# A change to a kernel

A Trainium2 kernel in raw Bass. Each change is traced through the code before it is run; then its result is given, and at the end why.

## The inputs

From the reference program:

~~~python
D_MODEL = 1024
BATCH = 1
SEQ = 128
DEPTH = 2
DEC_BATCH = 1
DEC_SEQ = 256
PAST_LEN = 128
GRID_W = 64
RW_HEADS = 4
RW_N = 64
RW_W = RW_HEADS * RW_N
RW_LORA_W = 64
RW_LORA_A = 64
RW_LORA_G = 128
RW_DIR = RW_LORA_W + RW_LORA_A + RW_LORA_G
RW_IN = 3 * RW_W + 2 * RW_DIR
RW_GN_EPS = 64e-5
GLA_HEADS = 4
GLA_DK = 32
GLA_DV = 64
GLA_QK = GLA_HEADS * GLA_DK
GLA_W = GLA_HEADS * GLA_DV
GLA_LORA = 16
GLA_DIR = GLA_LORA + GLA_W
GLA_IN = 2 * GLA_QK + GLA_W + 2 * GLA_DIR
GLA_TAU = 16.0
GLA_CHUNK = 64
DIFF_HEADS = 4
DIFF_D = 64
DIFF_W = DIFF_HEADS * 2 * DIFF_D
DIFF_IN = 3 * DIFF_W
Q_BLOCK = 128
ROPE_BASE = 10000.0
MIX_W = RW_W + GLA_W + DIFF_W
IN_W = RW_IN + GLA_IN + DIFF_IN
D_FF = 2816
N_MOD = 9
LN_EPS = 1e-5
NORM_EPS = 1e-6
ALPHA = (2 * DEPTH) ** 0.25
BETA = (8 * DEPTH) ** -0.25
F32 = jnp.float32
kernel_name = 'hybrid_rwkv7_gla_diffattn_dit_step'
~~~

The reference program's inputs, by name, type and shape:

~~~text
x_prompt: float32 [1, 128, 1024]
x_sample: float32 [1, 256, 1024]
state_rwkv: float32 [1, 2, 2, 4, 64, 64]
state_gla: float32 [1, 2, 2, 4, 32, 64]
cache_diff_k: float32 [1, 2, 128, 4, 128]
cache_diff_v: float32 [1, 2, 128, 4, 128]
c: float32 [1, 1024]
c_ctx: float32 [1024]
w_ada: float32 [2, 1024, 9216]
b_ada: float32 [2, 9216]
ln_g: float32 [2, 3, 1024]
ln_b: float32 [2, 3, 1024]
ffn_w_gate: float32 [2, 2, 1024, 2816]
ffn_w_up: float32 [2, 2, 1024, 2816]
ffn_w_down: float32 [2, 2, 2816, 1024]
w_in: float32 [2, 1024, 3872]
w_out: float32 [2, 1024, 1024]
rw_mu: float32 [2, 2, 1280]
rw_k_k: float32 [2, 256]
rw_k_a: float32 [2, 256]
rw_w0: float32 [2, 2, 256]
rw_w_up: float32 [2, 2, 64, 256]
rw_a0: float32 [2, 2, 256]
rw_a_up: float32 [2, 2, 64, 256]
rw_g_up: float32 [2, 2, 128, 256]
rw_r_k: float32 [2, 2, 4, 64]
rw_gn_g: float32 [2, 2, 256]
rw_gn_b: float32 [2, 2, 256]
gla_a_up: float32 [2, 2, 16, 128]
gla_a_b: float32 [2, 2, 128]
gla_gn_g: float32 [2, 64]
diff_lam: float32 [2, 4, 64]
diff_gn_g: float32 [2, 128]
~~~

## The kernel

This version passes the check below. Parts that the changes do not touch are left out, as marked.

~~~python
import math
from contextlib import ExitStack
import numpy as np
import concourse.bass as bass
from concourse import mybir
F32 = mybir.dt.float32
I32 = mybir.dt.int32
FR = mybir.dt.float32r
ALU = mybir.AluOpType
ACT = mybir.ActivationFunctionType
AX = mybir.AxisListType.X
P = 128
# ... lines 13 to 15 left out
GROUPS = 3
TOK = GROUPS * P
# ... lines 18 to 23 left out
RW_W = 256
# ... lines 25 to 28 left out
GLA_DK = 32
GLA_LORA = 16
GLA_TAU = 16.0
# ... lines 32 to 36 left out
LN_EPS = 1e-5
NORM_EPS = 1e-6
RW_GN_EPS = 64e-5
DECAY = -math.exp(-0.5)
CHUNK = 64
WPAD = TOK + 3
WIN = slice(1, WPAD - 1)
GLA_HALVES = (64, 32, 16)
GLA_BASE = 16
GLA_CLAMP = 80.0
# ... lines 47 to 61 left out
def pcol(g):
    return 1 + P * g + (g > 0)
# ... lines 64 to 135 left out
class Line:
    def __init__(self, eng, sem):
        self.eng, self.sem, self.n = eng, sem, 0
    def step(self, ins):
        ins.then_inc(self.sem, 1)
        self.n += 1
    def settle(self):
        self.eng.wait_ge(self.sem, self.n)
    def link(self, ins):
        self.step(ins)
        self.settle()
# ... lines 147 to 157 left out
def trunk_kernel(nc, x_in, c_in, consts, weights, w_ad, par_in, ln_in, row_in, bgate_in, rw_state_in, gla_state_in,
                 kc_in, vc_in, y_out, rw_out, gla_out, k_out, v_out, dumps=None):
    with ExitStack() as ctx:
        def sb(name, shape):
            return ctx.enter_context(nc.sbuf_tensor(name, shape, F32))
        every = []
        def sem(name, lasting=False):
            s = ctx.enter_context(nc.semaphore(name))
            if not lasting:
                every.append(s)
            return s
        ps = [ctx.enter_context(nc.psum_tensor(f"bank{i}", [P, 512], F32)) for i in range(8)]
# ... lines 170 to 190 left out
        def con(name):
            return const[:, CONST[name]]
        ident = con("ident")
# ... lines 194 to 227 left out
        psh = put(10 * WPAD).rearrange("p (i t) -> p i t", i=10)
# ... lines 229 to 238 left out
        praw = put(10 * WPAD).rearrange("p (i t) -> p i t", i=10)
# ... lines 240 to 255 left out
        gz = put(2 * TOK).rearrange("p (d t) -> p d t", d=2)
        ge = put(2 * TOK).rearrange("p (d t) -> p d t", d=2)
# ... lines 258 to 272 left out
        kr = put(2 * 2 * 2 * WPAD).rearrange("p (d i s t) -> p d i s t", d=2, i=2, s=2)
        be = put(2 * 2 * WPAD).rearrange("p (d i t) -> p d i t", d=2, i=2)
        kh = put(2 * 2 * WPAD).rearrange("p (d i t) -> p d i t", d=2, i=2)
        vt = put(GROUPS * RW_W).rearrange("p (g n) -> p g n", g=GROUPS)
# ... lines 277 to 280 left out
        def wide():
            return put(2 * WPAD).rearrange("p (i t) -> p i t", i=2)
        pp, kk, kn, rkd = wide(), wide(), wide(), wide()
        put.at = 0
        sw, sa, cs = wide(), wide(), wide()
# ... lines 286 to 292 left out
        put.at = ffn_mark + 2 * WPAD
# ... lines 294 to 296 left out
        assert put.at <= ffn_mark + 10 * WPAD
# ... lines 298 to 309 left out
        assert put.at <= ffn_mark + 10 * WPAD
# ... lines 311 to 319 left out
        att_max = small[:, 20:24].rearrange("p (b c) -> p b c", b=2)
        att_r = small[:, 24:28].rearrange("p (b c) -> p b c", b=2)
        att_sum = small[:, 28:52].rearrange("p (u c) -> p u c", c=2)
        diff_ss = small[:, 52:64]
        gla_ss = small[:, 64:88]
        gn_mean = small[:, 88:112]
        gn_var = small[:, 112:136]
        bonus = small[:, 136:160]
        diff_gn = lnrow[:, 1, 0:P]
        eps_col = sb("eps_col", [P, 1])
        arrived = [sem(f"arrived{s}") for s in range(RING)]
        used = sem("used")
        x_loaded = sem("x_loaded", True)
        y_stored = sem("y_stored", True)
        par_loaded = sem("par_loaded", True)
        lnrow_loaded = sem("lnrow_loaded", True)
        gate_bias_loaded = sem("gate_bias_loaded", True)
        meeting = sem("meeting")
# ... lines 338 to 407 left out
        rw_loaded = sem("rw_loaded", True)
        gla_silu = sem("gla_silu")
        gla_var = sem("gla_var")
        gla_std = sem("gla_std")
        squares = sem("squares")
# ... lines 413 to 418 stand in the diff
        lora_mm = sem("lora_mm")
        rates_ready = sem("rates_ready")
        cum_ready = sem("cum_ready")
        decay_exp = sem("decay_exp")
        decay_used = sem("decay_used")
# ... lines 424 to 478 left out
        with nc.Block() as block:
            @block.scalar
            def _(sc):
                sc.dma_start(silu_c[:, :, :], c_in).then_inc(x_loaded, 16)
                sc.dma_start(const[:, :], consts).then_inc(x_loaded, 16)
                sc.dma_start(x[:, :, :], x_in).then_inc(x_loaded, 16)
                sc.wait_ge(x_loaded, 16 * FIRST_DMAS)
                sc.activation(silu_c[:, :, :], silu_c[:, :, :], ACT.Silu)
            @block.vector
            def _(ve):
                ve.memset(eps_col[:, :], LN_EPS)
        with nc.Fori(0, DEPTH) as l:
            with nc.Block() as block:
                @block.sync
                def _(sp):
                    rounds = N_CHUNKS // RING
                    def load(n, slot):
                        sp.dma_start(ring[:, slot, :], weights[l, n]).then_inc(arrived[slot], 16)
                    for s in range(RING):
# ... lines 498 to 506 left out
                def _(pe):
                    def chunk(n, turn=0):
                        pe.wait_ge(arrived[n % RING], 16 * (n // RING + 1) + 16 * turn)
                    def modulation(j):
# ... lines 511 to 524 left out
                        for i in range(16):
                            if i % 4 == 0:
                                pe.wait_ge(mod_row_ready, 4 * j + i // 4 + 1)
                            mm = pe.matmul(ps[6][:, 2 * i:2 * i + 2], mod_row[0:2, i * P:i * P + P], ident[0:2, 0:2],
# ... lines 529 to 537 left out
                    def turn_x(j):
                        for k in range(KT):
# ... lines 540 to 542 left out
                            for g in range(GROUPS):
                                if k == 0 and j > 0:
                                    pe.wait_ge(x_ready, GROUPS * (j - 1) + g + 1)
                                mm = pe.transpose(bank[:, g * P:g * P + P], x[:, g, k * P:k * P + P], ident)
# ... lines 547 to 653 left out
                    def attention():
                        for u in range(8):
                            src = (qd if u < 4 else kd)[:, u % 4, P:TOK]
                            pe.matmul(ps[u][:, 0:LAT], con("rope_rot"), src, start=True, stop=True).then_inc(rope_mm, 1)
# ... lines 658 to 671 left out
                        def turn(u):
# ... lines 673 to 675 left out
                            for b in range(1 if u < HEADS else 3):
                                mm = pe.transpose(ps[6][:, b * P:b * P + P], att[:, u % 2, b * P:b * P + P], ident)
# ... lines 678 to 695 left out
                    def gla():
# ... lines 697 to 712 left out
                        for d in range(2):
                            for g in range(GROUPS):
                                mm = pe.transpose(ps[6 + d][:, g * P:g * P + P], g_kl[:, d, g * P:g * P + P], ident)
                            mm.then_inc(gla_keys_mm, 1)
                        pe.wait_ge(gla_keysT, 2)
                        for i in range(GROUPS):
                            for d in range(2):
# ... lines 720 to 733 left out
                                                   skip_group_check=True)
                                mm.then_inc(gla_out_mm, 1)
                                if i < 2:
                                    if i == 1:
                                        pe.wait_ge(gla_state, d + 1)
# ... lines 739 to 756 stand in the diff
                                    mm = pe.matmul(ps[4 * d + 2 * i + part][:, 0:WPAD - 2],
                                                   rw_up[lo:lo + 64, d, i * P:i * P + P],
                                                   psh[lo:lo + 64, 8 + d, WIN], start=True, stop=True)
                            mm.then_inc(lora_mm, 1)
                        for d in range(2):
                            pe.wait_ge(bonus_in, d + 1)
                            for g in range(GROUPS):
                                for i in range(2):
                                    mm = pe.matmul(ps[4 * d][:, 4 * g:4 * g + 4], rkd[:, i, pcol(g):pcol(g) + P],
                                                   r_k[:, d, i, :], start=(i == 0), stop=(i == 1))
                            mm.then_inc(bonus_mm, 1)
                    def rwkv_units():
                        for i in range(GROUPS):
                            for d in range(2):
                                t = slice(pcol(ORDER[d][i]), pcol(ORDER[d][i]) + P)
# ... lines 772 to 780 left out
                            for d in range(2):
                                t = slice(pcol(ORDER[d][i]), pcol(ORDER[d][i]) + P)
# ... lines 783 to 787 left out
                                for hp in range(2):
                                    pe.transpose(ps[4 * d + 3][:, hp * P:hp * P + P], be[:, d, hp, t], ident)
                                    mm = pe.transpose(ps[4 * d + 3][:, 256 + hp * P:256 + hp * P + P], kh[:, d, hp, t], ident)
# ... lines 791 to 809 left out
                            for d in range(2):
                                g = ORDER[d][i]
                                pe.wait_ge(inv_ready, 2 * (RW_LEVELS * i + RW_LEVELS - 1) + d + 1)
                                for h in range(HEADS):
                                    v = vt[:, g, 64 * h:64 * h + 64]
# ... lines 815 to 818 left out
                            for s in range(2):
                                for d in range(2):
                                    lo = 64 * (s if d == 0 else 1 - s)
                                    t = slice(pcol(ORDER[d][i]) + lo, pcol(ORDER[d][i]) + lo + 64)
# ... lines 823 to 914 left out
                def _(sc):
                    own = Line(sc, line_s)
                    def round_unit(stretch, u, place, turn=0, du=0):
# ... lines 918 to 920 left out
                        sc.activation(place, unit_of(FIRST[stretch], u), ACT.Copy).then_inc(w_rounded, 1)
                    def modulation(j):
                        for b in range(4):
                            sc.wait_ge(mod_row_mm, 6 * j + b + 1)
                            sc.activation(mod_row[0:2, b * 512:b * 512 + 512], ps[b][0:2, :],
                                          ACT.Copy).then_inc(mod_row_ready, 1)
                    def gates(j):
                        for c in range(2):
                            for n in range(2):
                                sc.wait_ge(gate_wide, 4 * j + 2 * c + n + 1)
                                sc.activation(gate[:, c, n * 512:n * 512 + 512], ps[4 + 2 * c + n][:, :], ACT.Copy,
                                              scale=1.0 if j == 1 else 0.5).then_inc(gate_ready, 1)
                    def turn_x(j):
# ... lines 934 to 938 left out
                        for k in range(1, KT, 2):
                            sc.wait_ge(turned, KT * j + k + 1)
                            sc.activation(full[:, k, 0:P], ps[1][:, 0:P], ACT.Identity, bias=cond[:, k, 0:1],
                                          scale=cond[:, 8 + k, 0:1])
                            sc.activation(full[:, k, P:TOK], ps[1][:, P:TOK], ACT.Identity, bias=cond[:, k, 1:2],
                                          scale=cond[:, 8 + k, 1:2]).then_inc(turn_odd, 1)
                        for k in range(KT):
# ... lines 946 to 949 left out
                            sc.activation(h_hi[:, k, :], full[:, k, :], ACT.Copy).then_inc(h_rounded, 1)
# ... lines 951 to 969 left out
                    def norm(j):
                        sc.wait_ge(stats_ready, j + 1)
                        sc.activation(ln_r[:, :, 0], ln_mv[:, :, 1], ACT.Sqrt, bias=eps_col[:, 0:1]).then_inc(std_ready, 1)
                        sc.wait_ge(rstd_ready, j + 1)
                        for g in range(GROUPS):
                            sc.activation(x[:, g, :], x[:, g, :], ACT.Identity, bias=ln_r[:, g, 2:3],
                                          scale=ln_r[:, g, 1:2]).then_inc(normed, 1)
                    def project():
# ... lines 978 to 993 left out
                        sc.activation(adT[0:64, :], ps[0][0:64, 0:TOK], ACT.Copy).then_inc(feat_out, 1)
                        for i in range(2 * N_FEAT):
# ... lines 996 to 1001 left out
                            if i < 10:
                                sc.activation(praw[:, i, 1:1 + P], bank[:, 0:P], ACT.Copy)
                                out = praw[:, i, pcol(1):pcol(1) + LAT]
                                src, scale = bank[:, P:TOK], 1.0
                            elif i < 12:
                                out, src, scale = (qg, bank[:, 0:TOK], GLA_DK ** -0.5) if i == 10 else (kg, bank[:, 0:TOK], 1.0)
                            elif i < 20:
                                out, src, scale = (qd if i < 16 else kd)[:, i % 4, :], bank[:, 0:TOK], 1.0
                            sc.activation(out, src, ACT.Copy, scale=scale).then_inc(feat_out, 1)
                        for u in range(GROUPS * N_TOKM):
# ... lines 1012 to 1019 left out
                            sc.activation(out, ps[(2 if q % 2 else 5) + g][:, 0:256], ACT.Copy).then_inc(tokm_out, 1)
                    def attention():
# ... lines 1022 to 1024 left out
                        sc.activation(lam4[:, 2:4], lam4[:, 0:2], ACT.Exp).then_inc(lam_exp, 1)
                        def exponents(u):
# ... lines 1027 to 1030 left out
                            for c in range(2):
                                ins = sc.activation(e_sb[:, u % 2, c, 0:n], ps[2 * (u % 3) + c][:, 0:n], ACT.Exp,
                                                    bias=att_max[:, u % 2, c:c + 1], scale=DIFF_D ** -0.5,
                                                    accum_out=att_sum[:, u, c:c + 1])
                            ins.then_inc(exp_done, 1)
                        def weights_out(u):
# ... lines 1037 to 1040 left out
                            sc.activation(attT[:, u % 2, 0:n], ps[6][:, 0:n], ACT.Copy).then_inc(weightsT_ready, 1)
                        def outputs(u):
# ... lines 1043 to 1046 left out
                            sc.activation(mixed[:, g, 512 + h * P:512 + h * P + P], ps[7][:, 0:P],
                                          ACT.Copy).then_inc(att_out, 1)
# ... lines 1049 to 1052 left out
                                weights_out(i - 2)
                            if i >= 3:
                                outputs(i - 3)
                        sc.wait_ge(att_var, 1)
                        sc.activation(diff_ss, diff_ss, ACT.Sqrt).then_inc(att_std, 1)
                        sc.wait_ge(stored, 32)
# ... lines 1059 to 1068 stand in the diff
                            sc.wait_ge(gla_dist, u + 1)
                            if u % GLA_LEVELS < GLA_LEVELS - 1:
                                own.link(sc.activation(g_exp[:, b, 0, :], g_dist[:, b, :], ACT.Abs))
                                sc.activation(g_exp[:, b, 0, :], g_exp[:, b, 0, :], ACT.Exp,
                                              scale=-1.0 / GLA_TAU).then_inc(gla_exp, 1)
                            else:
                                sc.activation(g_exp[:, b, 0, :], g_dist[:, b, :], ACT.Exp, scale=1.0 / GLA_TAU)
                                sc.activation(g_exp[:, b, 1, :], g_dist[:, b, :], ACT.Exp,
                                              scale=-1.0 / GLA_TAU).then_inc(gla_exp, 1)
                        for d in range(2):
                            sc.wait_ge(gla_last, d + 1)
                            sc.activation(g_e0[:, d, :], gb[:, d, :], ACT.Exp, scale=1.0 / GLA_TAU)
                            sc.activation(g_kl[:, d, :], g_kl[:, d, :], ACT.Exp, scale=1.0 / GLA_TAU).then_inc(gla_last_exp, 1)
                        for d in range(2):
                            sc.wait_ge(gla_keys_mm, d + 1)
                            sc.activation(g_klt[:, d, :], ps[6 + d][:, 0:TOK], ACT.Copy).then_inc(gla_keysT, 1)
                        for i in range(GROUPS):
                            for d in range(2):
                                sc.wait_ge(gla_out_mm, 2 * i + d + 1)
                                sc.activation(g_o[:, d, ORDER[d][i], :], ps[2 * (i % 2) + d][:, 0:GLA_W],
                                              ACT.Copy).then_inc(gla_out_read, 1)
                        sc.activation(gd[:, :, :, :], gd[:, :, :, :], ACT.Silu).then_inc(gla_silu, 1)
                        sc.wait_ge(gla_state, 2)
                        sc.dma_start(gla_out[l], g_st[:, :, 0, :]).then_inc(stored, 16)
                        sc.wait_ge(gla_var, 1)
                        sc.activation(gla_ss, gla_ss, ACT.Sqrt).then_inc(gla_std, 1)
# ... lines 1095 to 1112 stand in the diff
                                ins = sc.activation(sa[:, i, WIN], ps[4 * d + 2 * i + 1][:, 0:WPAD - 2], ACT.Sigmoid,
                                                    bias=a0[:, d, i:i + 1])
                            ins.then_inc(rates_ready, 1)
                            sc.wait_ge(cum_ready, d + 1)
                            sc.activation(pp[:, :, WIN], cs[:, :, WIN], ACT.Exp, scale=DECAY)
                            own.link(sc.activation(sw[:, :, WIN], sw[:, :, WIN], ACT.Exp, scale=DECAY))
                            sc.activation(cs[:, :, WIN], cs[:, :, WIN], ACT.Exp, scale=-DECAY).then_inc(decay_exp, 1)
                    def rwkv_units():
                        for i in range(GROUPS):
                            for d in range(2):
                                sc.wait_ge(raw_mm, 2 * i + d + 1)
                                sc.activation(bk[:, d, :], ps[4 * d + 3][:, :], ACT.Copy).then_inc(bk_ready, 1)
                            for v in range(1, RW_LEVELS):
                                for d in range(2):
                                    sc.wait_ge(lx_mm, 2 * ((RW_LEVELS - 1) * i + v - 1) + d + 1)
                                    sc.activation(wsb[:, d, :, :], ps[4 * d][:, :], ACT.Copy).then_inc(lx_ready, 1)
                    def rwkv_gates():
                        sc.dma_start(rw_out[l], st[:, :, 0, :]).then_inc(stored, 16)
                        for d in range(2):
                            for g in range(GROUPS):
                                sc.wait_ge(gates_mm, GROUPS * d + g + 1)
                                ins = sc.activation(ggate[:, d, g, :], ps[1 + 3 * d + g][:, 0:256], ACT.Copy)
                        ins.then_inc(gates_out, 1)
                        sc.wait_ge(rw_var, 1)
                        sc.activation(gn_var, gn_var, ACT.Sqrt).then_inc(rw_std, 1)
                        sc.wait_ge(stored, 64)
                    def mix_out():
                        for m in range(2):
                            round_unit("out", m, out_w_hi[:, m, :])
                        for k in range(1, KT, 2):
                            sc.wait_ge(mix_turned, k + 1)
                            sc.activation(mixT[:, k, :], ps[1][:, 0:TOK], ACT.Copy).then_inc(mix_odd, 1)
                        for k in range(KT):
# ... lines 1146 to 1149 left out
                            sc.activation(mixT_hi[:, k, :], mixT[:, k, :], ACT.Copy).then_inc(mix_rounded, 1)
# ... lines 1151 to 1180 left out
                def _(ve):
# ... lines 1182 to 1186 left out
                    def modulation(j):
                        ve.wait_ge(gate_bias_loaded, 16 * NMIX * l + 16 * (j + 1))
                        for n in range(2):
                            ve.wait_ge(mod_row_mm, 6 * j + 5 + n)
                            ins = ve.tensor_tensor(gate_row[:, n * 512:n * 512 + 512], ps[4 + n][0:2, :],
                                                   gate_row[:, n * 512:n * 512 + 512], ALU.add)
                        ins.then_inc(gate_row_ready, 1)
                        ve.wait_ge(mods_done, j + 1)
                        own.link(ve.tensor_tensor(cond[:, :, :], ps[6][:, 0:32].rearrange("p (i c) -> p i c", c=2),
                                                  b_mod[:, j, :].unsqueeze(2).to_broadcast([P, 16, 2]), ALU.add))
# ... lines 1197 to 1234 left out
                    def norm(j):
                        ve.wait_ge(acc_done, j + 1)
                        for g in range(GROUPS):
                            for n in range(2):
                                ins = ve.tensor_tensor(res_tmp[:, g, n * 512:n * 512 + 512], ps[2 + 2 * g + n][:, :],
                                                       gate[:, min(g, 1), n * 512:n * 512 + 512], ALU.mult)
                        ins.then_inc(acc_read, 1)
# ... lines 1242 to 1249 left out
                        for g in range(GROUPS):
                            ins = ve.bn_aggr(ln_mv[:, g, :], ln_stat[:, g, :])
                        ins.then_inc(stats_ready, 1)
# ... lines 1253 to 1330 left out
                    def gla():
                        own.step(ve.memset(g_att[:, :, :, :], 0.0))
                        for d in range(2):
                            ve.wait_ge(gla_log_abs, d + 1)
                            own.link(ve.scalar_tensor_tensor(gz[:, d, :], gz[:, d, :], 0.0, ge[:, d, :], ALU.min, ALU.subtract))
                            a, b, keep = gb[:, d, :], gz[:, d, :], gla_keep[:, d, :]
# ... lines 1337 to 1339 left out
                        def distance(u):
# ... lines 1341 to 1347 left out
                            ins = ve.tensor_tensor(out, b, b[:, :, at:at + 1].to_broadcast([P, TOK // width, width]),
                                                   ALU.subtract)
                            if v == GLA_LEVELS - 1:
                                own.link(ins)
                                ins = ve.tensor_scalar(g_dist[:, u % 2, :], g_dist[:, u % 2, :], -GLA_CLAMP * GLA_TAU,
                                                       GLA_CLAMP * GLA_TAU, ALU.max, ALU.min)
                            ins.then_inc(gla_dist, 1)
                        def scale(u):
# ... lines 1356 to 1362 left out
                        def read(u):
                            d, v = u // GLA_LEVELS, u % GLA_LEVELS
                            mask = gla_base[:, d, :] if v == GLA_LEVELS - 1 else halves[:, 1 - d, GLA_HALVES[v].bit_length() - 1, :]
                            mask = mask.bitcast(I32).unsqueeze(1).to_broadcast([P, GROUPS, P])
                            ve.wait_ge(gla_att_mm, u + 1)
                            for h in range(HEADS):
                                own.step(ve.copy_predicated(g_att[:, d, h, :].rearrange("p (g t) -> p g t", g=GROUPS), mask,
                                                            ps[4 * (u % 2) + h][:, 0:TOK].rearrange("p (g t) -> p g t", g=GROUPS)))
                            own.settle()
# ... lines 1372 to 1374 left out
                        for u in range(n + 1):
                            if u + 1 < n:
                                distance(u + 1)
                            if u < n:
                                scale(u)
                            if u >= 1:
                                read(u - 1)
                        for d in range(2):
                            b = gb[:, d, :].rearrange("p (g t) -> p g t", g=GROUPS)
                            last = b[:, :, P - 1:P] if d == 0 else b[:, :, 0:1]
                            ve.tensor_tensor(g_kl[:, d, :].rearrange("p (g t) -> p g t", g=GROUPS),
                                             last.to_broadcast([P, GROUPS, P]), b, ALU.subtract).then_inc(gla_last, 1)
# ... lines 1387 to 1390 left out
                        for i in range(2):
                            for d in range(2):
                                ve.wait_ge(gla_state_mm, 2 * i + d + 1)
                                if i == 0:
                                    ve.tensor_tensor(g_st[:, d, 0, :], ps[4 + d][:, 0:GLA_W], con("gla_blk"),
                                                     ALU.mult).then_inc(gla_state, 1)
                                else:
                                    end = P * ORDER[d][i] + (P - 1 if d == 0 else 0)
                                    own.link(ve.tensor_tensor(g_sq[:, d, 0, :], ps[4 + d][:, 0:GLA_W], con("gla_blk"), ALU.mult))
# ... lines 1400 to 1410 left out
                        own.link(ve.reciprocal(gla_ss, gla_ss))
                        own.link(ve.tensor_tensor(o, o, gla_ss.unsqueeze(2).to_broadcast(heads), ALU.mult))
                        own.link(ve.tensor_tensor(o, o, row("gla_g").unsqueeze(1).to_broadcast(heads), ALU.mult))
                        ve.wait_ge(gla_silu, 1)
                        own.link(ve.tensor_tensor(g_o[:, :, :, :], g_o[:, :, :, :], gd[:, :, :, :], ALU.mult))
                        own.step(ve.tensor_tensor(mixed[:, :, 256:512], g_o[:, 0, :, :], g_o[:, 1, :, :], ALU.add))
                    def rwkv():
                        own.step(ve.memset(st[:, :, 0, :], 0.0))
                        own.step(ve.tensor_scalar(ka1, prm("k_a"), -1.0, 1.0, ALU.mult, ALU.add))
                        for i in range(2):
                            own.step(ve.tensor_scalar(kn[:, i, WIN], psh[:, 4 + i, WIN], prm("k_k")[:, i:i + 1], None, ALU.mult))
                        own.settle()
# ... lines 1423 to 1433 stand in the diff
                            for i in range(2):
                                a, b, keep = cs[:, i, WIN], sw[:, i, WIN], rw_keep[:, d, WIN]
                                if d == 1:
                                    a, b, keep = a[:, ::-1], b[:, ::-1], keep[:, ::-1]
                                own.step(ve.tensor_tensor_scan(a, keep, b, 0.0, ALU.mult, ALU.add))
                            own.settle()
                            ve.tensor_tensor(sw[:, :, WIN], cs[:, :, WIN], sw[:, :, WIN], ALU.subtract).then_inc(cum_ready, 1)
                            for i in range(2):
                                own.step(ve.tensor_scalar(kn[:, i, WIN], sa[:, i, WIN], prm("k_a")[:, i:i + 1], ka1[:, i:i + 1],
                                                          ALU.mult, ALU.add))
# ... lines 1444 to 1449 stand in the diff
                            own.step(ve.tensor_tensor(kh[:, d, :, WIN], kn[:, :, WIN], cs[:, :, WIN], ALU.mult))
                            own.step(ve.tensor_tensor(be[:, d, :, WIN], sa[:, :, WIN], cs[:, :, WIN], ALU.mult))
                            own.step(ve.tensor_tensor(kr[:, d, :, 0, WIN], kk[:, :, WIN], sw[:, :, WIN], ALU.mult))
                            own.step(ve.tensor_tensor(kr[:, d, :, 1, WIN], r_, pp[:, :, WIN], ALU.mult))
                            for g in range(GROUPS):
                                first = pcol(g) + (CHUNK - 1 if d == 0 else 0)
                                own.step(ve.tensor_copy(pend[:, d, :, 2 * g:2 * g + 2], pp[:, :, first:first + CHUNK + 1:CHUNK]))
                            own.settle()
                            ve.wait_ge(bonus_mm, d + 1)
                            own.link(ve.tensor_copy(bonus[:, 12 * d:12 * d + 12], ps[4 * d][:, 0:12]))
                            ve.sem_inc(decay_used, 1)
                    def rwkv_units():
                        for i in range(GROUPS):
                            for d in range(2):
                                ve.wait_ge(prod_mm, 2 * i + d + 1)
                                mask = rw_mask[:, d, :].unsqueeze(1).to_broadcast([P, 2, 256])
                                for h in range(HEADS):
                                    own.step(ve.tensor_tensor(m4[:, d, h, :].rearrange("p (s n) -> p s n", s=2),
                                                              ps[4 * d + h][:, :].rearrange("p (s n) -> p s n", s=2), mask,
                                                              ALU.mult))
                                own.settle()
                                ve.sem_inc(prod_ready, 1)
                            for d in range(2):
                                ve.wait_ge(raw_mm, 2 * i + d + 1)
                                for h in range(2):
                                    own.step(ve.tensor_copy(am[:, d, h::2, :], ps[4 * d + h][:, 0:256].rearrange(
                                        "p (h n) -> p h n", h=2)))
                                own.settle()
                                wide = [P, HEADS, P]
                                m0 = halves[:, d, 0, :].unsqueeze(1).to_broadcast(wide)
                                m0t = halves[:, 1 - d, 0, :].unsqueeze(1).to_broadcast(wide)
                                one = ident.unsqueeze(1).to_broadcast(wide)
                                own.step(ve.tensor_tensor(xz[:, 0, d, :, :], m4[:, d, :, 0:P], m0t, ALU.mult))
                                own.step(ve.tensor_tensor(xz[:, 1, d, :, :], am[:, d, :, :], m0, ALU.mult))
                                own.settle()
                                own.step(ve.tensor_tensor(xz[:, 0, d, :, :], one, xz[:, 0, d, :, :], ALU.subtract))
                                ve.tensor_tensor(xz[:, 1, d, :, :], one, xz[:, 1, d, :, :], ALU.subtract).then_inc(inv_ready, 1)
                            for v in range(1, RW_LEVELS):
                                for d in range(2):
# ... lines 1489 to 1491 left out
                                    for s in range(n):
                                        ins = ve.tensor_tensor(xz[:, s, d, :, :], xz[:, s, d, :, :],
                                                               ps[4 * d + 1 + s][:, :].rearrange("p (h n) -> p h n", h=HEADS),
                                                               ALU.subtract)
                                    ins.then_inc(inv_ready, 1)
                            for s in range(2):
# ... lines 1498 to 1506 left out
                                for d in range(2):
# ... lines 1508 to 1511 left out
                                    blk = con("ones_blk").unsqueeze(1).to_broadcast([P, 2, P])
# ... lines 1513 to 1516 left out
                                    for hp in range(2):
                                        own.step(ve.tensor_scalar(state[:, hp * P:hp * P + P], stmp[:, d, hp * P:hp * P + P],
                                                                  pend[:, d, hp, 2 * g + c:2 * g + c + 1], None, ALU.mult))
                                    own.settle()
# ... lines 1521 to 1523 left out
                    def rwkv_gates():
# ... lines 1525 to 1529 left out
                        own.link(ve.tensor_tensor(y, y, gn_mean.unsqueeze(2).to_broadcast(heads), ALU.subtract))
# ... lines 1531 to 1533 left out
                        for d in range(2):
                            own.step(ve.tensor_tensor(
                                gtmp2[:, d, :, :].rearrange("p g (h n) -> p (g h) n", h=HEADS),
                                vt[:, :, :].rearrange("p g (h n) -> p (g h) n", h=HEADS),
                                bonus[:, 12 * d:12 * d + 12].unsqueeze(2).to_broadcast([P, 12, 64]), ALU.mult))
                        ve.wait_ge(rw_std, 1)
                        own.link(ve.reciprocal(gn_var, gn_var))
                        own.link(ve.tensor_tensor(y, y, gn_var.unsqueeze(2).to_broadcast(heads), ALU.mult))
                        for d in range(2):
                            wide = [P, GROUPS, 256]
                            gain = row("gn_g")[:, 256 * d:256 * d + 256].unsqueeze(1).to_broadcast(wide)
                            shift = row("gn_b")[:, 256 * d:256 * d + 256].unsqueeze(1).to_broadcast(wide)
# ... lines 1546 to 1550 left out
                        own.step(ve.tensor_tensor(mixed[:, :, 0:256], yall[:, 0, :, :], yall[:, 1, :, :], ALU.add))
# ... lines 1552 to 1590 left out
                def _(po):
                    def norm(j):
                        for g in range(GROUPS):
                            po.wait_ge(scaled, GROUPS * j + g + 1)
                            po.tensor_tensor(x[:, g, :], x[:, g, :], lnrow[:, 1, :], ALU.add).then_inc(x_ready, 1)
                        if j < NMIX - 1:
                            po.dma_start(gate_row[:, :], bgate_in[l, :, j + 1, :]).then_inc(gate_bias_loaded, 16)
                        if j == 1:
                            po.wait_ge(x_ready, GROUPS * (j + 1))
                            po.dma_start(lnrow[:, :, :], ln_in[l, j + 1].partition_broadcast(P)).then_inc(lnrow_loaded, 16)
                    def rwkv_units():
                        for i in range(GROUPS):
                            for v in range(1, RW_LEVELS):
                                for d in range(2):
                                    if v == 1:
                                        po.wait_ge(inv_ready, 2 * RW_LEVELS * i + d + 1)
                                    else:
                                        po.wait_ge(lx_mm, 2 * ((RW_LEVELS - 1) * i + v - 2) + d + 1)
                                    po.tensor_tensor(off[:, d, :, :], am[:, d, :, :],
                                                     halves[:, d, v, :].unsqueeze(1).to_broadcast([P, HEADS, P]),
                                                     ALU.mult).then_inc(off_ready, 1)
                    po.dma_start(par[:, :], par_in[l]).then_inc(par_loaded, 16)
                    po.dma_start(wad[:, :, :], w_ad[l]).then_inc(par_loaded, 16)
                    po.dma_start(rows[:, :], row_in[l].partition_broadcast(P)).then_inc(par_loaded, 16)
                    po.dma_start(gate_row[:, :], bgate_in[l, :, 0, :]).then_inc(gate_bias_loaded, 16)
                    po.dma_start(kc, kc_in[l]).then_inc(par_loaded, 16)
                    po.dma_start(vc, vc_in[l]).then_inc(par_loaded, 16)
                    po.dma_start(lnrow[:, :, :], ln_in[l, 0].partition_broadcast(P)).then_inc(lnrow_loaded, 16)
                    meet = Meeting(po)
                    norm(0)
                    meet()
                    meet()
# ... lines 1623 to 1628 stand in the diff
                    po.dma_start(lnrow[:, :, :], ln_in[l, 1].partition_broadcast(P)).then_inc(lnrow_loaded, 16)
                    meet()
                    norm(1)
                    norm(2)
            for q in every:
                nc.gpsimd.sem_clear(q)
# ... lines 1635 to 1640 left out
def kernel(**inputs):
# ... lines 1642 to 1716 left out
    cc = np.stack([a["c_ctx"], a["c"][0]], 1).reshape(KT, P, 2).transpose(1, 0, 2)
    ins = {"x_in": xx, "c_in": cc, "consts": shape_constants(), "weights": weights, "w_ad": ad, "par_in": par,
# ... lines 1719 to 1738 left out
~~~

## The check

Each version is built for the chip and then run in the instruction-level simulator with its race detector on. The run must end, and the outputs must be finite and agree with the reference within bounds. A version can fail by a data race, a semaphore race, a deadlock, NaN or inf, wrong values, a read of memory that it has not written, or a refusal by the build. The simulator fills memory that was never written with NaN and refuses most reads of bytes that still belong to an earlier tile. The race detector takes semaphore waits and drains, with what follows from them, as order. Queue order serves between TensorE's matmuls and transposes, except in the row-tile case below; on another engine it does not order a compute instruction's write after an earlier compute instruction's read, whatever the distance. It also counts as data races, when nothing orders them, two engines on one PSUM bank and 32-partition quadrant, reads included; two matmuls from different row tiles of one tiling mode into one bank and quadrant; and two Pool instructions in which different Q7 cores both read or both write the same 16 partitions, the cores being counted from each operand's start partition. A wait on an engine's compute instruction covers its earlier compute instructions. Most reads of SBUF or PSUM bytes last written under another tensor's name are refused, padding included.

## Change 1, to the kernel above

~~~diff
--- before.py
+++ after.py
@@ -413,6 +413,7 @@
         norm_mm = sem("norm_mm")
         norm_sq = sem("norm_sq")
         norm_root = sem("norm_root")
+        kk_ready = sem("kk_ready")
         values_mm = sem("values_mm")
         values_out = sem("values_out")
         lora_in = sem("lora_in")
@@ -739,18 +740,20 @@
                                     pe.matmul(ps[4 + d][:, 0:GLA_W], g_klt[:, d, t], vg[:, g, :], start=True,
                                               stop=True).then_inc(gla_state_mm, 1)
                     def rwkv():
+                        for g in range(GROUPS):
+                            for i in range(2):
+                                mm = pe.transpose(ps[6 + g // 2][:, g % 2 * 256 + i * P:g % 2 * 256 + i * P + P],
+                                                  psh[:, 6 + i, pcol(g):pcol(g) + P], ident)
+                        mm.then_inc(values_mm, 1)
                         pe.wait_ge(squares, 1)
                         for i in range(2):
-                            mm = pe.matmul(ps[i][:, 0:WPAD - 2], con("ones_blk"), kk[:, i, WIN], start=True, stop=True)
+                            mm = pe.matmul(ps[4 + i][:, 0:WPAD - 2], con("ones_blk"), kk[:, i, WIN], start=True, stop=True)
                         mm.then_inc(norm_mm, 1)
-                        for g in range(GROUPS):
-                            for i in range(2):
-                                mm = pe.transpose(ps[2 + g][:, i * P:i * P + P], psh[:, 6 + i, pcol(g):pcol(g) + P], ident)
-                        mm.then_inc(values_mm, 1)
-                        pe.wait_ge(norm_sq, 1)
-                        pe.wait_ge(values_out, 1)
-                        pe.wait_ge(lora_in, 1)
-                        for d in range(2):
+                        for d in range(2):
+                            pe.wait_ge(lora_in, d + 1)
+                            if d == 1:
+                                pe.wait_ge(norm_sq, 1)
+                                pe.wait_ge(values_out, 1)
                             for i in range(2):
                                 for part in range(2):
                                     lo = 64 * part
@@ -1059,10 +1062,12 @@
                     def gla():
                         for d in range(2):
                             sc.wait_ge(gla_log_mm, d + 1)
-                            own.link(sc.activation(gz[:, d, :], ps[6 + d][:, 0:TOK], ACT.Identity,
+                            own.step(sc.activation(gz[:, d, :], ps[6 + d][:, 0:TOK], ACT.Identity,
                                                    bias=prm("gla_b")[:, d:d + 1]))
-                            own.link(sc.activation(ge[:, d, :], gz[:, d, :], ACT.Abs))
-                            own.link(sc.activation(ge[:, d, :], ge[:, d, :], ACT.Exp, scale=-1.0))
+                        own.settle()
+                        own.link(sc.activation(ge[:, :, :], gz[:, :, :], ACT.Abs))
+                        own.link(sc.activation(ge[:, :, :], ge[:, :, :], ACT.Exp, scale=-1.0))
+                        for d in range(2):
                             sc.activation(ge[:, d, :], ge[:, d, :], ACT.Ln, bias=1.0).then_inc(gla_log_abs, 1)
                         for u in range(2 * GLA_LEVELS):
                             b = u % 2
@@ -1095,18 +1100,19 @@
                         sc.wait_ge(stored, 48)
                     def rwkv():
                         for d in range(2):
-                            sc.activation(psh[0:64, 8 + d, WIN], psh[0:64, 8 + d, WIN], ACT.Tanh)
-                            ins = sc.activation(psh[:, d, WIN], psh[:, d, WIN], ACT.Sigmoid)
-                        ins.then_inc(lora_in, 1)
+                            sc.activation(psh[0:64, 8 + d, WIN], psh[0:64, 8 + d, WIN], ACT.Tanh).then_inc(lora_in, 1)
+                        for d in range(2):
+                            sc.activation(psh[:, d, WIN], psh[:, d, WIN], ACT.Sigmoid)
                         sc.wait_ge(values_mm, 1)
                         for g in range(GROUPS):
-                            ins = sc.activation(vt[:, g, :], ps[2 + g][:, 0:256], ACT.Copy)
+                            ins = sc.activation(vt[:, g, :], ps[6 + g // 2][:, g % 2 * 256:g % 2 * 256 + 256], ACT.Copy)
                         ins.then_inc(values_out, 1)
                         sc.wait_ge(norm_sq, 1)
-                        sc.activation(sw[:, :, WIN], sw[:, :, WIN], ACT.Sqrt).then_inc(norm_root, 1)
+                        sc.activation(pp[:, :, WIN], pp[:, :, WIN], ACT.Sqrt).then_inc(norm_root, 1)
                         for d in range(2):
                             sc.wait_ge(lora_mm, d + 1)
-                            sc.wait_ge(decay_used, d + 1)
+                            if d == 1:
+                                sc.wait_ge(decay_used, 1)
                             for i in range(2):
                                 sc.activation(sw[:, i, WIN], ps[4 * d + 2 * i][:, 0:WPAD - 2], ACT.Sigmoid,
                                               bias=w0[:, d, i:i + 1])
@@ -1423,11 +1429,8 @@
                         ve.tensor_tensor(kk[:, :, WIN], kn[:, :, WIN], kn[:, :, WIN], ALU.mult).then_inc(squares, 1)
                         ve.wait_ge(norm_mm, 1)
                         for i in range(2):
-                            ins = ve.tensor_scalar(sw[:, i, WIN], ps[i][:, 0:WPAD - 2], 1e-24, None, ALU.max)
+                            ins = ve.tensor_scalar(pp[:, i, WIN], ps[4 + i][:, 0:WPAD - 2], 1e-24, None, ALU.max)
                         ins.then_inc(norm_sq, 1)
-                        ve.wait_ge(norm_root, 1)
-                        own.link(ve.reciprocal(sw[:, :, WIN], sw[:, :, WIN]))
-                        ve.tensor_tensor(kk[:, :, WIN], kn[:, :, WIN], sw[:, :, WIN], ALU.mult).then_inc(decay_used, 1)
                         k_, r_ = psh[:, 4:6, WIN], psh[:, 2:4, WIN]
                         for d in range(2):
                             ve.wait_ge(rates_ready, d + 1)
@@ -1444,6 +1447,7 @@
                             own.settle()
                             own.link(ve.tensor_tensor(kn[:, :, WIN], kn[:, :, WIN], k_, ALU.mult))
                             ve.tensor_tensor(rkd[:, :, WIN], r_, kn[:, :, WIN], ALU.mult).then_inc(bonus_in, 1)
+                            ve.wait_ge(kk_ready, 1)
                             own.step(ve.tensor_tensor(sa[:, :, WIN], sa[:, :, WIN], kk[:, :, WIN], ALU.mult))
                             own.settle()
                             ve.wait_ge(decay_exp, d + 1)
@@ -1623,6 +1627,8 @@
                     po.dma_start(g_st[:, :, 1, :], gla_state_in[l]).then_inc(gla_loaded, 16)
                     meet()
                     po.dma_start(st[:, :, 1, :], rw_state_in[l]).then_inc(rw_loaded, 16)
+                    po.wait_ge(norm_root, 1)
+                    po.tensor_tensor(kk[:, :, WIN], kn[:, :, WIN], pp[:, :, WIN], ALU.divide).then_inc(kk_ready, 1)
                     meet()
                     rwkv_units()
                     meet()
~~~

### Trace

**Step 1. The diff, hunk by hunk.**
- Hunk 1 adds the semaphore `kk_ready`.
- Hunk 2 (PE `rwkv`) moves the value transposes first, into banks 6 and 7, and the norm matmuls from banks 0,1 to 4,5. `lora_in` is now waited at d+1. `norm_sq` and `values_out` are waited only at d=1.
- Hunk 3 (Scalar `gla`) merges Abs and Exp over both directions of `gz`/`ge`.
- Hunk 4 (Scalar `rwkv`) counts `lora_in` per Tanh and reads values from banks 6,7. The square root moves from `sw` to `pp`, and `decay_used` is waited only at d=1, value 1.
- Hunk 5 (Vector) writes the clamped norm into `pp` from banks 4,5. The `norm_root` wait, the reciprocal, the `kk` product and its `decay_used` increment are removed.
- Hunk 6 adds `ve.wait_ge(kk_ready, 1)` after `bonus_in`.
- Hunk 7 (Pool) waits `norm_root`, then computes `kk = kn / pp` and increments `kk_ready`.

**Step 2. `kk_ready` itself.** It is not `lasting`, so `sem` appends it to `every` and `nc.gpsimd.sem_clear(q)` clears it each layer. It has one increment, to 1. Vector waits for 1 twice, at d=0 and d=1. Only that one increment can meet the wait.

**Step 3. PE banks and values.** Group g, half i goes to `ps[6 + g // 2]` at column `g % 2 * 256 + i * P`. g=0 gives bank 6 columns 0 and 128, g=1 gives bank 6 columns 256 and 384, and g=2 gives bank 7 columns 0 and 128. The last ends at 512 in bank 6, which fits. Scalar reads `ps[6 + g // 2][:, g % 2 * 256:...+256]` after `values_mm` 1, the same places. Norm matmuls write `ps[4 + i][:, 0:385]`, one bank each, and Vector reads them after `norm_mm`. Values and norm use different banks, so Scalar and Vector do not collide.

**Step 4. Can LoRA matmuls overwrite unread banks?** At d=0 they write banks 0 to 3, which nothing in the new `rwkv` uses earlier. At d=1 they write `ps[4 + 2*i + part]`, banks 4 to 7. `pe.wait_ge(norm_sq, 1)` covers 4,5 and `pe.wait_ge(values_out, 1)` covers 6,7. While PE fills 4 to 7, Scalar reads 0 to 3 after `lora_mm` 1. The bonus matmuls at d=0 write bank 0 after `bonus_in` 1, which follows `rates_ready` 1, so Scalar's reads of bank 0 are complete.

**Step 5. `lora_in` per direction.** PE at d reads `psh[0:64, 8+d]` (Tanh output) and `psh[64:128, 8+d]`, which Tanh leaves alone. The increment rides on the Tanh of that d, so value d+1 covers it. The sigmoids on `psh[:, d]` now carry no increment of their own, but the `values_out` increment stands behind them on Scalar, and a wait on an engine's compute instruction covers its earlier compute instructions.

**Step 6. Scalar `gla`.** Both Identity instructions are stepped, then `own.settle()` waits for both. Abs over both halves is linked, and Exp is linked. Ln on half d increments `gla_log_abs`. Vector rewrites `gz[:, d]` after d+1, by which time Abs has completed through its link. At d=0 Vector reads `ge[0]` while Scalar may run Ln on `ge[1]`; these are disjoint.

**Step 7. `decay_used`.** The old increments were one after the `kk` product and one per direction. Now only `ve.sem_inc(decay_used, 1)` at the end of each direction is left. Scalar's wait for 1 before d=1 is met by the end of Vector's d=0. Scalar at d=0 writes `sw` with no wait. Vector no longer writes `sw` for the norm, so no new conflict within `rwkv` arises there. What else overlays `sw` is in lines left out.

**Step 8. Is there a cycle?** Vector raises `norm_sq`, Scalar takes it and raises `norm_root`, Pool divides and raises `kk_ready`, and Vector waits for that at d=0 after `bonus_in`. Scalar's d=0 needs `lora_mm` 1, which PE gives after `squares` 1 and `lora_in` 1. PE at d=1 needs `norm_sq` and `values_out`, both issued before Scalar's loop. No cycle closes among the printed lines.

**Step 9. Pool's write of `kk`.** The previous readers and writers are Vector's squares and PE's norm matmuls. The chain is `squares`, `norm_mm`, `norm_sq`, `norm_root`, then Pool, so all are ordered before it. `kk` is read next by Vector after `kk_ready`. The operands are fp32 in SBUF, and Pool touches no PSUM. The Trainium skill does not say whether divide is accepted in this form on Pool; nothing printed refuses it.

**Step 10. Pool's read of `kn`: does anything finish it before Vector overwrites `kn`?** Previously Vector consumed `kn` itself, and its `norm_root` wait stood before the loop. Now Vector goes from `norm_sq` into d=0:
- `ve.wait_ge(rates_ready, 1)`;
- the scans into `cs`, a settle, and the `cum_ready` subtraction;
- `own.step(ve.tensor_scalar(kn[:, i, WIN], sa[:, i, WIN], ...))`, which writes `kn`;
- a settle, then `kn * k_` into `kn`, then `rkd`;
- only then `ve.wait_ge(kk_ready, 1)`.

The write to `kn` stands ahead of the only wait that covers Pool's division. `rates_ready` comes from Scalar, which issued `norm_root` earlier but never waits for Pool. It therefore proves that Pool was allowed to start, not that it finished. The skill's architecture overview describes the engines as independent processors joined only by semaphores. No edge runs from Pool's read of `kn` to Vector's write of the same bytes.

**Step 11. Pool's read of `pp`.** Scalar at d=0 runs `sc.wait_ge(cum_ready, 1)` and then `sc.activation(pp[:, :, WIN], cs[:, :, WIN], ACT.Exp, scale=DECAY)`. `cum_ready` is raised by Vector before its `kk_ready` wait, so it carries nothing from Pool. This is a second unordered write after a read, on `pp`.

**Step 12. Does timing hide it?** Pool's division starts beside four sigmoids on Scalar and two scans on Vector, so it may well finish first and leave correct numbers. Between instructions of different engines the detector counts only order from waits and drains, with what follows from them, and neither pair has any. The meetings stand before and after this stretch, not between these instructions.

**Step 13. Weighing.** Bank moves, counts and the `gla` merge hold. The `kn` pair (Pool read, Vector write) and the `pp` pair (Pool read, Scalar write) lack order on every schedule, in the first layer. No earlier deadlock or bad read shows, and the only earlier risk is a refusal of Pool's divide, which has no printed support. The forecast is a data race, on `kn` or `pp`.

Verdict before the run: it fails with a data race (chance of passing: 4 in 100).

### Result

The version was refused by the build.

~~~text
AssertionError: tensor_tensor on nc.gpsimd: divide with in0 dt.float32, in1 dt.float32 and out dt.float32 has no Pool-engine datapath: with a floating-point out the Pool engine runs only pow, or add, subtract and mult on floating-point inputs (neuron-cc: NCC_IBIR766 "the Pool engine only supports pow/add/subtract/mult for float TensorTensor", or NCC_IXCG966 / NCC_IXCG083 when in0 is a 32- or 64-bit integer); use nc.vector.tensor_tensor
  line 1733, in kernel: trunk_kernel(nc, *args)
  line 1594, in trunk_kernel: @block.gpsimd
  line 1631, in _: po.tensor_tensor(kk[:, :, WIN], kn[:, :, WIN], pp[:, :, WIN], ALU.divide).then_inc(kk_ready, 1)
~~~

## Trying a fix

The build refuses line 1631: `tensor_tensor` on Pool with `ALU.divide`, fp32 in0, in1 and out. The message allows Pool only pow, or add, subtract and mult, for a floating-point output. Hunk 7 set this off by folding Vector's old reciprocal and product into one division; step 9 left its support open. No other Pool `divide` is printed. The repair needs an accepted operation fed by the inverse root. Vector can take `norm_root` and invert `pp`; a new count lets Pool multiply, so the product stays on Pool. Steps 10 and 11 also stand: the multiply still reads `kn` and `pp`, while `kk_ready` is waited after the `kn` write and after `cum_ready`. The wait has to precede the subtraction that raises `cum_ready`; one place then covers both.

~~~diff
--- before.py
+++ after.py
@@ -415,4 +415,5 @@
         norm_root = sem("norm_root")
         kk_ready = sem("kk_ready")
+        root_inverse = sem("root_inverse")
         values_mm = sem("values_mm")
         values_out = sem("values_out")
@@ -1432,4 +1433,6 @@
                             ins = ve.tensor_scalar(pp[:, i, WIN], ps[4 + i][:, 0:WPAD - 2], 1e-24, None, ALU.max)
                         ins.then_inc(norm_sq, 1)
+                        ve.wait_ge(norm_root, 1)
+                        ve.reciprocal(pp[:, :, WIN], pp[:, :, WIN]).then_inc(root_inverse, 1)
                         k_, r_ = psh[:, 4:6, WIN], psh[:, 2:4, WIN]
                         for d in range(2):
@@ -1441,4 +1444,5 @@
                                 own.step(ve.tensor_tensor_scan(a, keep, b, 0.0, ALU.mult, ALU.add))
                             own.settle()
+                            ve.wait_ge(kk_ready, 1)
                             ve.tensor_tensor(sw[:, :, WIN], cs[:, :, WIN], sw[:, :, WIN], ALU.subtract).then_inc(cum_ready, 1)
                             for i in range(2):
@@ -1448,5 +1452,4 @@
                             own.link(ve.tensor_tensor(kn[:, :, WIN], kn[:, :, WIN], k_, ALU.mult))
                             ve.tensor_tensor(rkd[:, :, WIN], r_, kn[:, :, WIN], ALU.mult).then_inc(bonus_in, 1)
-                            ve.wait_ge(kk_ready, 1)
                             own.step(ve.tensor_tensor(sa[:, :, WIN], sa[:, :, WIN], kk[:, :, WIN], ALU.mult))
                             own.settle()
@@ -1628,6 +1631,6 @@
                     meet()
                     po.dma_start(st[:, :, 1, :], rw_state_in[l]).then_inc(rw_loaded, 16)
-                    po.wait_ge(norm_root, 1)
-                    po.tensor_tensor(kk[:, :, WIN], kn[:, :, WIN], pp[:, :, WIN], ALU.divide).then_inc(kk_ready, 1)
+                    po.wait_ge(root_inverse, 1)
+                    po.tensor_tensor(kk[:, :, WIN], kn[:, :, WIN], pp[:, :, WIN], ALU.mult).then_inc(kk_ready, 1)
                     meet()
                     rwkv_units()
~~~

Pool now runs an fp32 multiply, which the message allows. `root_inverse` orders the inversion before it. `kk_ready` orders its reads before Vector's `kn` writes and, through `cum_ready`, before Scalar's Exp into `pp`. No cycle appears: `norm_root` needs neither `rates_ready` nor Pool. The added semaphore rises to 1 and is cleared with `every`. The remaining risk is a hazard in an overlay or meeting among the left-out lines; a pass is likely. Chance of passing: 89 in 100.

The patched version passed the check.

The run confirms that the build accepts the Pool multiply and that the patched order passes; it was not run on a chip. The patch cures the fault for the check. It gives up part of hunk 5: Vector again waits for `norm_root` and inverts, and at d=0 `cum_ready` now waits for Pool. The try's "has to precede" is too strict: a separate `kk_ready` wait on Scalar before its `pp` Exp would let Vector wait after `cum_ready`, though still before its `kn` write. The `kn` and `pp` races were never run unpatched.

## Why change 1 failed

The deciding rule comes from the build's message: a floating-point `tensor_tensor` on Pool must use an operator that Pool runs, and division is not one. Before the change these lines were protected because the inversion was `ve.reciprocal` and the product a multiplication, both on Vector. The refusal comes while the kernel is built, before the simulator starts.

On a chip. The build refuses this version, so no program exists and nothing reaches a chip.

The trace in hindsight. Step 9 did not settle the divide. It said "nothing printed refuses it" and so left an operand check at the absence of a rule. The operator and the engine were printed, and step 9 itself took the operands as fp32; what was missing was the builder's operator list for Pool. Step 13 named the refusal as a risk but ranked the races first, although a refusal precedes any simulated access; its forecast of a data race was wrong. Step 7 says that Scalar at d=0 writes `sw` with no wait, but `sc.wait_ge(lora_mm, d + 1)` still stands before that write; only the `decay_used` wait is gone there.

Steps 10 and 11 hold by the printed code, though no run showed those races. The patched version has neither: Vector waits for `kk_ready` before the subtraction that raises `cum_ready`. That wait precedes Vector's `kn` write and, through `cum_ready`, Scalar's `Exp` into `pp`.

To carry over. When elementwise work moves from Vector or Scalar to Pool, check the operator together with the operand dtypes against what Pool runs, before tracing any order; by this message a floating-point `divide` in `tensor_tensor` is refused there.
